# A change to a kernel

A Trainium2 kernel in raw Bass. Each change is traced through the code before it is run; then its result is given, and at the end why.

## The inputs

From the reference program:

~~~python
D_MODEL = 1024
BATCH = 1
SEQ = 4096
DEPTH = 1
D_MIX = D_MODEL
D_POOL = D_MIX // 2
D_MLSTM = D_MIX - D_POOL
POOL_WINDOWS = (2, 4, 8, 16)
N_POOL_GROUPS = len(POOL_WINDOWS)
POOL_GROUP_DIM = D_POOL // N_POOL_GROUPS
N_HEADS = 4
HEAD_DIM = D_MLSTM // N_HEADS
CONV_WIDTH = 4
CHUNK = 128
EPS = 1e-6
OFF_U = 0
OFF_ZP = OFF_U + D_POOL
OFF_Q = OFF_ZP + D_POOL
OFF_K = OFF_Q + D_MLSTM
OFF_V = OFF_K + D_MLSTM
OFF_O = OFF_V + D_MLSTM
OFF_ZM = OFF_O + D_MLSTM
OFF_G = OFF_ZM + D_MLSTM
D_IN_PROJ = OFF_G + 2 * N_HEADS
kernel_name = "hymba_pool_mlstm_adaln_block"
_drawn_inputs = setup_inputs
def setup_inputs(seed: int = 0) -> dict:
    key = jax.random.key(seed)
    ks = jax.random.split(key, 16)
    nrm = jax.random.normal
    f32 = jnp.float32
    x = nrm(ks[0], (BATCH, SEQ, D_MODEL), f32)
    c = nrm(ks[1], (BATCH, D_MODEL), f32)
    norm_g = 1.0 + 0.02 * nrm(ks[2], (DEPTH, D_MODEL), f32)
    w_ada = 0.5 * D_MODEL ** -0.5 * nrm(ks[3], (DEPTH, D_MODEL, 3 * D_MODEL), f32)
    b_ada = 0.01 * nrm(ks[4], (DEPTH, 3 * D_MODEL), f32)
    w_in = D_MODEL ** -0.5 * nrm(ks[5], (DEPTH, D_MODEL, D_IN_PROJ), f32)
    b_igate = 0.1 * nrm(ks[6], (DEPTH, N_HEADS), f32)
    b_fgate = jnp.linspace(3.0, 6.0, N_HEADS, dtype=f32)[None, :] + 0.1 * nrm(ks[7], (DEPTH, N_HEADS), f32)
    b_gates = jnp.concatenate([b_igate, b_fgate], axis=-1)
    conv_w = 0.5 * nrm(ks[8], (DEPTH, CONV_WIDTH, 2 * D_MLSTM), f32)
    conv_b = 0.02 * nrm(ks[9], (DEPTH, 2 * D_MLSTM), f32)
    w_pool = POOL_GROUP_DIM ** -0.5 * nrm(ks[10], (DEPTH, N_POOL_GROUPS, POOL_GROUP_DIM, POOL_GROUP_DIM), f32)
    ls_pool = 1.0 + 0.1 * nrm(ks[11], (DEPTH, D_POOL), f32)
    mh_norm_g = 1.0 + 0.02 * nrm(ks[12], (DEPTH, D_MLSTM), f32)
    w_out = D_MIX ** -0.5 * nrm(ks[13], (DEPTH, D_MIX, D_MODEL), f32)
    final_g = 1.0 + 0.02 * nrm(ks[14], (D_MODEL,), f32)
    return {"x": x, "c": c, "norm_g": norm_g, "w_ada": w_ada, "b_ada": b_ada,
            "w_in": w_in, "b_gates": b_gates, "conv_w": conv_w, "conv_b": conv_b,
            "w_pool": w_pool, "ls_pool": ls_pool, "mh_norm_g": mh_norm_g,
            "w_out": w_out, "final_g": final_g}
def setup_inputs(seed=0):
    import zlib
    import numpy as np
    out = dict(_drawn_inputs(seed))
    spreads = {}
    factors = {'norm_g': 8.0,
     'b_ada': 8.0,
     'conv_b': 64.0,
     'ls_pool': 3.945,
     'mh_norm_g': 64.0,
     'final_g': 8.827,
     'conv_w': 3.968}
    for name, (base, spread) in spreads.items():
        noise = np.random.default_rng([zlib.crc32(name.encode()), seed]).standard_normal(out[name].shape)
        drawn = base * np.exp(spread * noise) if base else spread * noise
        out[name] = __import__('jax').numpy.asarray(drawn.astype(out[name].dtype))
    for name, factor in factors.items():
        out[name] = (out[name] * factor).astype(out[name].dtype)
    return out
~~~

## The kernel

This version passes the check below. Parts that the changes do not touch are left out, as marked.

~~~python
from contextlib import ExitStack
import numpy as np
import concourse.bass as bass
from concourse import mybir
F32 = mybir.dt.float32
F32R = mybir.dt.float32r
BF16 = mybir.dt.bfloat16
ALU = mybir.AluOpType
ACT = mybir.ActivationFunctionType
AX = mybir.AxisListType
P = 128
D = 1024
# ... lines 13 to 16 left out
NC = BLK // P
NH = 4
# ... lines 19 to 77 left out
def build(nc, x, c, norm_g, w_ada, b_ada, w_in, b_gates, conv_w, conv_b, w_pool, ls_pool, mh_norm_g,
# ... lines 79 to 82 left out
    with ExitStack() as ctx:
# ... lines 84 to 97 left out
        w_hi, w_lo = w_split[:, :, 0:512], w_split[:, :, 512:1024]
        wv_hi, wv_lo = w_split[:, :, 0:WV], w_split[:, :, V_LO:V_LO + WV]
        w_kept = nc.dram_tensor("w_kept", [UNITS, P, SLOT], F32, kind="Internal").ap()
        mixp_hi = nc.alloc_sbuf_tensor_at("sb_mixp_hi", [P, NH, BLK], F32R, offset=mixp_at)
        mixp_lo = nc.alloc_sbuf_tensor_at("sb_mixp_lo", [P, NH, BLK], F32R, offset=mixp_at + NH * BLK * 4)
        mixm_hi, mixm_lo = sb("mixm_hi", [P, 2, NH, P], F32R), sb("mixm_lo", [P, 2, NH, P], F32R)
        qT, kT, oz = sb("qT", [P, NH, BLK]), sb("kT", [P, NC, NH, P]), sb("oz", [P, NH, BLK])
        v = sb("v", [P, NC, NH, P + 1])
        shifted = sb("shifted", [P, 2, HALO + BLK])
        acc_cv = sb("acc_cv", [P, HALO + BLK])
        tanh = sb("tanh", [P, BLK])
        halo_qk, halo_u = sb("halo_qk", [P, 8, CW - 1]), sb("halo_u", [P, NH, HALO])
        silu_zp = sb("silu_zp", [P, BLK])
        dmat_q_in = sb("dmat_q_in", [P, 2, NH, P])
        dmat, q_in = dmat_q_in[:, 0, :, :], dmat_q_in[:, 1, :, :]
        k_w = sb("k_w", [P, NH, P])
        hm = sb("hm", [P, NH, P])
        cmem = sb("cmem", [P, NH, P + 1])
        x_in = sb("x_in", [P, 2, D])
        x_res = sb("x_res", [P, 2, D])
        full = [dmat, k_w]
        normed = qT[:, :, :].rearrange("p (a h) n -> p a (h n)", a=2)
        junk = tanh[:, :].bitcast(BF16)
        fg = sb("fg", [P, D])
        wpool = q_in
        cst = sb("cst", [P, K_END])
        warm = sb("warm", [P, NH, 15])
        par = sb("par", [P, C_END])
        gain, shift = sb("gain", [P, KT]), sb("shift", [P, KT])
        silu_c = sb("silu_c", [P, KT])
        mg4_ls2 = sb("mg4_ls2", [P, 2, NH])
        mg4, ls2 = mg4_ls2[:, 0, :], mg4_ls2[:, 1, :]
        bg = sb("bg", [P, 8])
        ones = sb("ones", [P, 1])
        g_pre = sb("g_pre", [P, NC, 8])
        g_abs, g_e, lf = sb("g_abs", [P, 16]), sb("g_e", [P, 16]), sb("lf", [P, 16])
        b_cum = sb("b_cum", [P, 32])
        a_pad, same_row = sb("a_pad", [P, 32]), sb("same_row", [P, P])
        inter_row = silu_zp[0:16, 0:P]
        aT, cmax, mp_diag = silu_zp[0:16, 0:P], silu_zp[0:16, P:2 * P], silu_zp[0:16, 2 * P:2 * P + 16]
        diag = sb("diag", [P, 16])
        m_prev, m_last = sb("m_prev", [P, 20]), sb("m_last", [P, 16])
        mp_col = sb("mp_col", [16, 1])
        m_row = sb("m_row", [P, P])
        m_row_all, inter_row_all = sb("m_row_all", [P, BLK]), sb("inter_row_all", [P, BLK])
        keys_kept = nc.dram_tensor("keys_kept", [BLK, NH, P], F32, kind="Internal").ap()
        hm_kept = nc.dram_tensor("hm_kept", [2, P, BLK], F32, kind="Internal").ap()
        rows_kept = nc.dram_tensor("rows_kept", [2, 16, P], F32, kind="Internal").ap()
        expo = sb("expo", [P, 3, 16])
        den_rden = sb("den_rden", [P, 2, NH])
        den, rden = den_rden[:, 0, :], den_rden[:, 1, :]
        h_sq, h_var, h_rs = sb("h_sq", [P, NH]), sb("h_var", [P, NH]), sb("h_rs", [P, NH])
        x_sq, x_var, x_rs = sb("x_sq", [P, 8]), sb("x_var", [P, 8]), sb("x_rs", [P, 8])
        o_sq, o_var, o_rs = sb("o_sq", [P, 2]), sb("o_var", [P, 2]), sb("o_rs", [P, 2])
        mhalf = sb("mhalf", [P, NH])
        acc = [bank("acc0"), bank("acc1")]
        sco = bank("sco")
        bro = bank("bro")
        num = [bank("num0"), bank("num1")]
        kv = [bank("kv0"), bank("kv1")]
        turned = [num[0], num[1], num[0], num[1], acc[0], acc[1], acc[0], acc[1]]
        v_left = [kv[j // 2][:, 256 * (j % 2):256 * (j % 2) + 256] for j in range(NC)]
        v_right = [sco, bro, num[0], num[1]]
        x_turned_to = [kT[:, 0:2, :, :].rearrange("p c (h b) t -> p (c h) b t", b=2),
                       dmat_q_in[:, :, :, :].rearrange("p a (h b) t -> p (a h) b t", b=2)]
        x_sums_at = [bro[:, 0:NC]] * 3 + [kv[1][:, 384:384 + NC]]
        conv = [acc_cv[:, HALO:], hm[:, :, :].rearrange("p h t -> p (h t)")]
        keys_squared = [conv[1], conv[0], shifted[:, 0, HALO:], shifted[:, 1, HALO:]]
        fold_raw = [dmat[:, :, :].rearrange("p h t -> p (h t)"), x_in[:, 0, 0:512]]
        fold_turned = k_w
        ident, tri, bigm = cst[:, K_ID:K_ID + P], cst[:, K_TRI:K_TRI + P], cst[:, K_BIG:K_BIG + P]
        cst_loaded, par_loaded, misc_loaded = sem("cst_loaded"), sem("par_loaded"), sem("misc_loaded")
        rows_zeroed, mhalf_ready = sem("rows_zeroed"), sem("mhalf_ready")
        fg_loaded = sem("fg_loaded")
        ada_loaded, gate_loaded = [sem(f"ada_loaded{g}") for g in range(8)], [sem(f"gate_loaded{k}") for k in range(KT)]
        modulated = sem("modulated")
        ada_summed, ada_used = sem("ada_summed"), sem("ada_used")
        gate_step, gate_summed = sem("gate_step"), sem("gate_summed")
        wout_loaded = [sem(f"wout_loaded{k}") for k in range(KT)]
        wout_scaled, wout_hi_done, wout_lo_done = sem("wout_scaled"), sem("wout_hi_done"), sem("wout_lo_done")
        w_loaded = [sem(f"w_loaded{i}") for i in range(RING)]
        w_hi_done, w_lo_done, w_used = sem("w_hi_done"), sem("w_lo_done"), sem("w_used")
        wg_loaded = [sem(f"wg_loaded{i}") for i in range(RING)]
        w_kept_done = [sem(f"w_kept_done{i}") for i in range(RING)]
        par_T, par_ready, c_tanh, silu_c_ready = sem("par_T"), sem("par_ready"), sem("c_tanh"), sem("silu_c_ready")
        gate_bc = sem("gate_bc")
        x_loaded = [sem("x_loaded0"), sem("x_loaded1")]
        x_sq_done, x_var_done, x_rs_done, x_scaled = sem("x_sq_done"), sem("x_var_done"), sem("x_rs_done"), sem("x_scaled")
        x_summed, x_turned, same_row_ready = sem("x_summed"), sem("x_turned"), sem("same_row_ready")
        x_T, h_full, h_hi, h_lo = sem("x_T"), sem("h_full"), sem("h_hi"), sem("h_lo")
        g_pre_ready, g_abs_done, g_ln_done, lf_ready = sem("g_pre_ready"), sem("g_abs_done"), sem("g_ln_done"), sem("lf_ready")
        g_exp_done = sem("g_exp_done")
        a_ready, diag_ready, m_ready = sem("a_ready"), sem("diag_ready"), sem("m_ready")
        inter_row_ready, expo_ready, expo_done = sem("inter_row_ready"), sem("expo_ready"), sem("expo_done")
        rows_kept_done = sem("rows_kept_done")
        m_row_loaded, inter_row_loaded = sem("m_row_loaded"), sem("inter_row_loaded")
        m_row_read, q_in_ready = sem("m_row_read"), sem("q_in_ready")
        fold_loaded = [sem("fold_loaded0"), sem("fold_loaded1")]
        fold_T, fold_T_copied, fold_mm = sem("fold_T"), sem("fold_T_copied"), sem("fold_mm")
        fold_hi, fold_lo = sem("fold_hi"), sem("fold_lo")
        fold_kept = [sem("fold_kept0"), sem("fold_kept1")]
        y_ready = sem("y_ready")
        keys_turned, keys_kept_done, keys_loaded = (
            sem("keys_turned"), sem("keys_kept_done"), [sem("keys_loaded0"), sem("keys_loaded1")])
        hm_turned, hm_kept_done, hm_loaded, hm_mixed = (
            sem("hm_turned"), sem("hm_kept_done"), sem("hm_loaded"), sem("hm_mixed"))
        bro_full, bro_free = sem("bro_full"), sem("bro_free")
        sco_full, sco_free = sem("sco_full"), sem("sco_free")
        acc_full = sem("acc_full")
        acc_free = [sem("acc_free0"), sem("acc_free1")]
        v_done, v_copied_act, v_copied_dve = sem("v_done"), sem("v_copied_act"), sem("v_copied_dve")
        shifted_free, conv_done = sem("shifted_free"), sem("conv_done")
        tanh_ready, qk_ready, o_tanh = sem("tanh_ready"), sem("qk_ready"), sem("o_tanh")
        pooled_ready, d_exp, k_w_ready = sem("pooled_ready"), sem("d_exp"), sem("k_w_ready")
        num_done, kv_done, h_ready, c_done = sem("num_done"), sem("kv_done"), sem("h_ready"), sem("c_done")
        h_sq_done, h_var_done, h_rs_done, hm_ready = sem("h_sq_done"), sem("h_var_done"), sem("h_rs_done"), sem("hm_ready")
        y_hi, y_lo, m_hi, m_lo = sem("y_hi"), sem("y_lo"), sem("m_hi"), sem("m_lo")
        res_loaded = [sem("res_loaded0"), sem("res_loaded1")]
        stored = [sem("stored0"), sem("stored1")]
        o_sq_done, o_var_done, o_rs_done, o_ready = (
            sem("o_sq_done"), sem("o_var_done"), sem("o_rs_done"), sem("o_ready"))
        dve_step = sem("dve_step")
        block = ctx.enter_context(nc.Block())
        gate_sum = x_in[:, 1, :]
        w_in_v = w_in[0].rearrange("(k p) n -> p k n", p=P)
        w_ada_v = w_ada[0].rearrange("(k p) n -> p k n", p=P)
        def reach(eng, sem, value):
            if not (isinstance(value, int) and value <= 0):
                eng.wait_ge(sem, value)
        def unit_used(eng, b, m):
# ... lines 228 to 261 left out
        def _(sp):
# ... lines 263 to 357 left out
                sp.wait_ge(ada_used, 8)
                sp.dma_start(wo_raw[:, k, :], w_out[0, P * k:P * k + P, :]).then_inc(wout_loaded[k], 16)
            load_x_first(0)
            load_x_first(1)
            load_ada(0)
            load_ada(1)
            load_x_first(2)
            load_x_first(3)
            load_ada(2)
            load_raw(0)
            load_raw(1)
            load_ada(3)
            load_raw(2)
            load_raw(3)
            load_ada(4)
            load_ada(5)
            load_raw(4)
            load_raw(5)
            load_ada(6)
            load_ada(7)
            load_raw(6)
            load_raw(7)
            for k in range(KT):
                load_gate(k)
            sp.dma_start(bg[:, :], b_gates[0].partition_broadcast(P)).then_inc(misc_loaded, 16)
            sp.dma_start(wpool[:, :, :], w_pool[0].rearrange("g c d -> c g d")).then_inc(misc_loaded, 16)
            sp.dma_start(warm[:, :, :].rearrange("p g n -> p (g n)"), consts[:, K_END:K_END + K_COR]).then_inc(misc_loaded, 16)
            sp.dma_start(fg[:, :], final_g.partition_broadcast(P)).then_inc(fg_loaded, 16)
            def one_block(b, last, first=False, second=False):
                wout_units = {V_UNITS + 2 * k + 8: k for k in range(KT)} if first else {}
                if first:
                    keep_w(0)
                    keep_w(1)
                for m in range(V_UNITS if first else LOW, UNITS):
                    if first:
                        if m - 4 in KEEP_FIRST and m >= TILE_UNITS:
                            keep_w(m - 4)
                        if m - 5 in KEEP_FIRST and V_UNITS + 5 <= m < TILE_UNITS:
                            keep_w(m - 5)
                        if m in RAW_NO:
                            load_raw(m)
                        else:
                            f = U_UNITS.index(m)
                            if before(m) in KEEP_FIRST:
                                kept_wait(before(m))
                            sp.wait_ge(fold_kept[f % 2], 32 * (f // 2 + 1))
                            load_w(b, m)
                        if m - 6 in range(V_UNITS):
                            keep_w(m - 6)
                        if m in (14, 16):
                            load_fold((m - 14) // 2)
                    elif second:
                        if m - 5 in KEEP_SECOND:
                            keep_w(m - 5, 1)
                        if m in KEEP_SECOND:
                            load_raw(m, 1)
                        else:
                            if before(m) in KEEP_SECOND:
                                kept_wait(before(m))
                            load_w(b, m)
                    else:
# ... lines 419 to 428 stand in the diff
                        keep_keys(b, (m - 33) // 2)
                    if m in (41, 45, 49, 53):
                        load_keys(b, (m - 41) // 4)
                    if m in (50, 54):
                        keep_hm(b, (m - 50) // 4)
                    if m in (51, 55):
                        load_hm(b, (m - 51) // 4)
                    if m == 50:
                        load_res(b, 0)
                        load_res(b, 1)
                if first:
                    for m in range(UNITS - 4, UNITS):
                        if m in RAW_NO:
                            keep_w(m)
                    for m in range(UNITS - LOW, UNITS):
                        if m in RAW_NO:
                            kept_wait(m)
                if not last:
                    for m in range(UNITS + 1, UNITS + LOW):
                        load_w(b, m)
                        if m == UNITS + 3:
                            keep_hm(b, 2)
                    load_hm(b, 2)
                    load_x(b + 1, 2)
                    keep_hm(b, 3)
                    load_x(b + 1, 3)
                    load_hm(b, 3)
                    load_w(b, UNITS)
                else:
                    for j in (2, 3):
                        keep_hm(b, j)
                        load_hm(b, j)
                store(b, 0)
                load_res(b, 2)
                store(b, 1)
                load_res(b, 3)
                store(b, 2)
                store(b, 3)
            one_block(0, False, True)
            for b in range(1, NB - 1):
                one_block(b, False, second=b == 1)
            one_block(NB - 1, True)
            for i in range(2):
                sp.wait_ge(stored[i], 16 * 2 * NB)
        @block.tensor
        def _(pe):
            def split3(dst, st_hi, st_lo, mv_hi, mv_lo, start, stop):
                pe.matmul(dst, st_hi, mv_hi, start=start, stop=False)
                pe.matmul(dst, st_hi, mv_lo, start=False, stop=False)
                return pe.matmul(dst, st_lo, mv_hi, start=False, stop=stop)
            def x_sums(nb, c):
                if nb == 1 and c == 0:
                    pe.wait_ge(same_row_ready, 1)
                pe.wait_ge(x_sq_done, nb * NC + (c + 1))
                pe.matmul(x_sums_at[c], same_row[:, :], x_sq[:, NC * (c % 2):NC * (c % 2) + NC], start=True,
                          stop=True).then_inc(x_summed, 1)
            pe.wait_ge(cst_loaded, 16)
            pe.wait_ge(par_loaded, 16 * 7)
            pe.transpose(acc[0][:, 0:P], hm[:, 0, :], ident).then_inc(par_T, 1)
            def ada(s):
                for g in (2 * s, 2 * s + 1):
# ... lines 490 to 510 left out
            def gate_broadcast():
                pe.wait_ge(gate_summed, 1)
                pe.wait_ge(v_copied_act, 1)
                for n in range(KT):
                    dst = kv[n // 4][:, chunk(n % 4)]
                    pe.matmul(dst, col(par, C_BA + 2 * KT + n), ident, start=True, stop=False)
                    last = pe.matmul(dst, col(ones, 0), gate_sum[:, chunk(n)], start=False, stop=True)
                last.then_inc(gate_bc, 1)
            pe.wait_ge(silu_c_ready, 1)
            pe.wait_ge(par_ready, 1)
            def one_block(b, last_block, first=False, second=False):
# ... lines 522 to 593 left out
                def fold_transposed(f):
# ... lines 595 to 599 left out
                    for i in range(4):
                        last = pe.transpose(num[0][:, chunk(i)], fold_raw[f % 2][:, chunk(i)], ident)
                    last.then_inc(fold_T, 1)
                def fold_product(f):
                    pe.wait_ge(fold_T_copied, f + 1)
                    if f:
                        pe.wait_ge(fold_lo, f)
                    for i in range(4):
                        last = pe.matmul(num[1][:, chunk(i)], fold_turned[:, i, :], wpool[:, f // 2, :], start=True, stop=True)
                    last.then_inc(fold_mm, 1)
                for t, (name, i) in enumerate(TILES[:16]):
                    tile(name, i)
                    if t == 3 and first:
                        gate_broadcast()
                    if t == 0:
                        bro_wait(1)
                        pe.wait_ge(lf_ready, b + 1)
                        pe.matmul(bro[:, 0:16], tri, lf[:, :], start=True, stop=True)
                        pe.matmul(bro[:, 16:32], col(ones, 0), lf[:, :], start=True, stop=True).then_inc(bro_full, 1)
                    if t == 2:
                        bro_wait(2)
                        pe.wait_ge(a_ready, b + 1)
                        pe.transpose(bro[0:32, chunk(0)], a_pad[:, :], ident).then_inc(bro_full, 1)
                    if t == 4:
                        bro_wait(3)
                        pe.wait_ge(diag_ready, b + 1)
                        pe.matmul(bro[:, 0:16], col(ones, 0), diag[:, :], start=True, stop=True).then_inc(bro_full, 1)
                    if t == 6:
                        bro_wait(4)
                        pe.wait_ge(m_ready, b + 1)
                        pe.transpose(bro[:, chunk(0)], m_row[:, :], ident).then_inc(bro_full, 1)
                    if first and 0 <= t - FOLD_TILE - 1 < 2 * NH:
                        fold_product(t - FOLD_TILE - 1)
                    if first and 0 <= t - FOLD_TILE < 2 * NH:
                        fold_transposed(t - FOLD_TILE)
                def heads_to_scores(j):
                    if j == 0:
                        pe.wait_ge(qk_ready, b * 8 + 8)
                        pe.wait_ge(v_copied_act, b + 1)
                        pe.wait_ge(v_copied_dve, b + 1)
                    reach(pe, sco_free, b * S_USES + SCO["qk", j])
                    for h in range(NH):
                        last = pe.matmul(sco[:, chunk(h)], kT[:, j, h, :], qT[:, h, chunk(j)], start=True, stop=True)
                    last.then_inc(sco_full, 1)
                def numerator_and_update(j):
                    if first and j == 0:
                        pe.wait_ge(fold_lo, 2 * NH)
                    pe.wait_ge(sco_free, b * S_USES + (SCO["qk", j] + 1))
                    pe.wait_ge(q_in_ready, b * NC + (j + 1))
                    reach(pe, h_ready, b * NC + j)
                    for h in range(NH):
                        dst = num[h // 2][:, 129 * (h % 2):129 * (h % 2) + 129]
                        pe.matmul(dst, dmat[:, h, :], v[:, j, h, :], start=True, stop=False)
                        last = pe.matmul(dst, q_in[:, h, :], cmem[:, h, :], start=False, stop=True)
                    last.then_inc(num_done, 1)
                    pe.wait_ge(k_w_ready, b * NC + (j + 1))
                    if first and j == 0:
                        pe.wait_ge(wout_scaled, KT)
                    for h in range(NH):
                        last = pe.matmul(kv[h // 2][:, 129 * (h % 2):129 * (h % 2) + 129], k_w[:, h, :], v[:, j, h, :],
                                         start=True, stop=True)
                    last.then_inc(kv_done, 1)
# ... lines 662 to 671 stand in the diff
                    if first and i == 0:
                        pe.wait_ge(wout_lo_done, KT)
                    if i % 2 == 0:
                        pe.wait_ge(m_lo, b * NC + (j + 1))
                    for h in range(NH):
                        split3(dst[:, :], mixm_hi[:, j % 2, h, :], mixm_lo[:, j % 2, h, :],
                               wo_hi[:, NH + h, cols], wo_lo[:, NH + h, cols], h == 0, False)
                def out_p(i):
                    j, cols = i // 2, slice(512 * (i % 2), 512 * (i % 2) + 512)
                    dst = acc[TASK["out", i] % 2]
                    if i == 0:
                        pe.wait_ge(y_lo, b * NH + NH)
                    for g in range(NH):
                        last = split3(dst[:, :], mixp_hi[:, g, chunk(j)], mixp_lo[:, g, chunk(j)],
                                      wo_hi[:, g, cols], wo_lo[:, g, cols], False, g == NH - 1)
                    last.then_inc(acc_full, 1)
                out_m(0)
                out_m(1)
# ... lines 690 to 698 stand in the diff
            one_block(NB - 1, True)
        @block.scalar
        def _(act):
            def split_w(m, b=0):
                if m not in (RAW_NO if b == 0 else KEEP_SECOND):
                    return
                act.wait_ge(w_loaded[slot(m)], 16 * (b * SLOT_LOADS[slot(m)] + RANK[m] + 1))
                if m < V_UNITS:
                    act.wait_ge(wg_loaded[m], 16)
                hi, lo = halves(m)
                act.activation(w_split[:, slot(m), hi], w_raw[:, slot(m), lo], ACT.Copy).then_inc(w_hi_done, 1)
            def square_first(c):
                act.wait_ge(x_loaded[c % 2], x_count(0, c))
                act.activation(junk, (x_in, x_res)[c // 2][:, c % 2, :], ACT.Square,
                               accum_out=x_sq[:, c % 2:c % 2 + 1]).then_inc(x_sq_done, 1)
            def x_blocks(c):
                return x_in[:, c % 2, :].rearrange("p (k j n) -> p j k n", k=KT, j=NC)
            def prep_sq(nb, c):
                act.wait_ge(x_loaded[c % 2], x_count(nb, c))
                for j in range(NC):
                    at = NC * (c % 2) + j
                    last = act.activation(junk[:, 256 * j:256 * j + 256].rearrange("p (k n) -> p k n", n=32), x_blocks(c)[:, j, :, :],
                                          ACT.Square, accum_out=x_sq[:, at:at + 1])
                last.then_inc(x_sq_done, 1)
            def prep_scale(nb, c):
                act.wait_ge(x_rs_done, nb * NC + (c + 1))
                for j in range(NC):
                    at = NC * (c % 2) + j
                    last = act.activation(x_blocks(c)[:, j, :, :], x_blocks(c)[:, j, :, :], ACT.Copy, scale=x_rs[:, at:at + 1])
                last.then_inc(x_scaled, 1)
            def prep_hi(nb, p):
                act.wait_ge(h_full, nb * PREPS + (p + 1))
                act.activation(hT_part(hT_hi, p // 2, p % 2), four_k(p // 2, p % 2), ACT.Copy).then_inc(h_hi, 1)
            act.wait_ge(par_ready, 1)
            act.activation(tanh[:, 0:KT], par[:, C_C:C_C + KT], ACT.Tanh, scale=0.5).then_inc(c_tanh, 1)
            act.wait_ge(silu_c_ready, 1)
            def scale_first(c):
                act.wait_ge(x_rs_done, c + 1)
                src = (x_in, x_res)[c // 2][:, c % 2, :]
                act.activation(src, src, ACT.Copy, scale=x_rs[:, c % 2:c % 2 + 1]).then_inc(x_scaled, 1)
            def hi_first(i):
                c, half = i % NC, i // NC
                act.wait_ge(h_full, i + 1)
                act.activation(hT_hi[:, 4 * half:4 * half + 4, chunk(c)], full[i % 2][:, :, :], ACT.Copy).then_inc(h_hi, 1)
            for half in range(2):
                for c in (2 * half, 2 * half + 1):
                    reach(act, x_sq_done, c)
                    square_first(c)
                for c in (2 * half, 2 * half + 1):
                    scale_first(c)
            for m in range(4):
                split_w(m)
            for i in range(PREPS):
                if i in (2, 3, 4, 5):
                    split_w(i + 2)
                hi_first(i)
            def wout_high(k):
                act.wait_ge(wout_scaled, k + 1)
                act.activation(wo_hi[:, k, :], wo_raw[:, k, :], ACT.Copy).then_inc(wout_hi_done, 1)
            def one_block(b, last_block, first=False, second=False):
                def acc_wait(name, i):
# ... lines 760 to 773 left out
                def v_copy(n):
                    return act.activation(v[:, 2 * n:2 * n + 2, 0:2, 0:P],
                                          kv[n][:, :].rearrange("p (j h d) -> p j h d", h=2, d=P), ACT.Copy)
# ... lines 777 to 806 left out
                def fold_turn(f):
                    act.wait_ge(fold_T, f + 1)
# ... lines 809 to 904 left out
                for j in range(NC):
# ... lines 906 to 933 left out
                    if j >= 2 and not last_block:
# ... lines 935 to 942 left out
                    if j == 3 and not last_block:
# ... lines 944 to 946 left out
                def out_sq(j):
                    t = TASK["out", 2 * j + 1]
                    act.wait_ge(acc_free[t % 2], b * (TASKS // 2) + (t // 2 + 1))
                    if j == 0 and not last_block:
# ... lines 951 to 953 left out
                    elif j == 1 and not last_block:
# ... lines 955 to 960 left out
                if not last_block:
                    prep_scale(b + 1, 1)
                squares(3)
                if not last_block:
                    act.wait_ge(h_sq_done, b * NC + NC)
                    prep_sq(b + 1, 2)
                for i in range(8):
                    if i in (0, 2, 4) and not last_block:
# ... lines 969 to 974 left out
                    if i == 1 and not last_block:
                        act.wait_ge(o_sq_done, b * NC + 1)
                        prep_sq(b + 1, 3)
                    if i in (1, 3) and not last_block:
                        prep_scale(b + 1, i // 2 + 2)
                    if i == 5 and not last_block:
# ... lines 981 to 987 left out
        def _(pool):
# ... lines 989 to 1022 left out
            def one_block(b, last_block, first=False, second=False):
# ... lines 1024 to 1031 left out
                for j in range(NC):
# ... lines 1033 to 1035 left out
                    if j == 3 and not last_block:
# ... lines 1037 to 1040 left out
                if not last_block:
                    x_rsqrt(b + 1, 1)
                h_rsqrt(3)
                for i in range(8):
                    if i in (0, 2, 4) and not last_block:
                        prep_lo(b + 1, i)
                        prep_lo(b + 1, i + 1)
                    if i in (1, 3) and not last_block:
# ... lines 1049 to 1052 left out
                    if i == 5 and not last_block:
# ... lines 1054 to 1060 left out
        def _(dve):
# ... lines 1062 to 1079 left out
            def prep_var(nb, c):
                in_turn()
                dve.wait_ge(x_summed, (nb - 1) * NC + (c + 1))
                V.tensor_scalar(x_var[:, NC * (c % 2):NC * (c % 2) + NC], x_sums_at[c], 1.0 / D, EPS, ALU.mult,
                                ALU.add).then_inc(x_var_done, 1)
                did(x_var_done, nb * NC + (c + 1))
            def prep_turn(nb, c):
                in_turn()
                dve.wait_ge(x_scaled, nb * NC + (c + 1))
                reach(dve, h_lo, nb * PREPS + 2 * (c - 2) + 2)
                V.transpose(x_turned_to[c % 2].rearrange("p a b t -> p (a b) t") if c % 2 else x_turned_to[0],
                            x_in[:, c % 2, :]).then_inc(x_turned, 1)
                did(x_turned, (nb - 1) * NC + (c + 1))
# ... lines 1093 to 1188 left out
            def wout_scale(k):
                in_turn()
                dve.wait_ge(gate_bc, 1)
                dve.wait_ge(wout_loaded[k], 16)
                for n in range(2):
                    s = slice(512 * n, 512 * n + 512)
                    last = V.tensor_tensor(wo_raw[:, k, s], wo_raw[:, k, s], kv[n][:, :], ALU.mult)
# ... lines 1196 to 1212 left out
            def one_block(b, last_block, first=False):
# ... lines 1214 to 1228 left out
                def gates_read():
# ... lines 1230 to 1236 left out
                    V.tensor_copy(v[:, 0, 2:4, 0:P], sco[:, 0:256].rearrange("p (h d) -> p h d", d=P)).then_inc(sco_free, 1)
                    V.tensor_copy(v[:, 1, 2:4, 0:P], bro[:, 0:256].rearrange("p (h d) -> p h d", d=P)).then_inc(bro_free, 1)
# ... lines 1239 to 1246 left out
                def log_gates():
                    in_turn()
                    bro_read(1)
                    V.tensor_copy(b_cum[:, :], bro[:, 0:32]).then_inc(bro_free, 1)
# ... lines 1251 to 1254 left out
                def running_max():
                    in_turn()
                    bro_read(2)
                    V.tensor_copy(aT, bro[0:16, chunk(0)]).then_inc(bro_free, 1)
# ... lines 1259 to 1263 left out
                def maxima():
                    in_turn()
                    bro_read(3)
                    for j in range(NC):
                        s, n = slice(NH * j, NH * j + NH), slice(NH * j + NH, NH * j + 2 * NH)
                        step(V.tensor_tensor(m_last[:, s], m_prev[:, s], bro[:, s], ALU.max))
# ... lines 1270 to 1285 left out
                def exponents():
                    in_turn()
                    bro_read(4)
                    V.tensor_tensor(expo[:, 0, :], b_cum[:, 0:16], bro[:, 0:16], ALU.add).then_inc(bro_free, 1)
# ... lines 1290 to 1382 left out
                def update_c(j):
                    in_turn()
                    dve.wait_ge(kv_done, b * NC + (j + 1))
                    for h in range(NH):
                        last = V.scalar_tensor_tensor(cmem[:, h, :], cmem[:, h, :], expo[:, 2, NH * j + h:NH * j + h + 1],
                                                      kv[h // 2][:, 129 * (h % 2):129 * (h % 2) + 129], ALU.mult, ALU.add)
# ... lines 1389 to 1409 left out
                def y_low(g):
                    in_turn()
                    dve.wait_ge(y_hi, b * NH + (g + 1))
                    V.tensor_tensor(mixp_lo[:, g, :], silu_zp[:, :], mixp_hi[:, g, :].bitcast(F32),
                                    ALU.subtract).then_inc(y_lo, 1)
                    did(y_lo, b * NH + (g + 1))
                def m_mixed(j):
                    in_turn()
                    dve.wait_ge(hm_loaded, 64 * (b * NC + (j + 1)))
                    V.tensor_tensor(oz[:, :, chunk(j)], kT[:, j, :, :], oz[:, :, chunk(j)], ALU.mult).then_inc(hm_mixed, 1)
                    did(hm_mixed, b * NC + (j + 1))
                def m_low(j):
                    in_turn()
                    dve.wait_ge(m_hi, b * NC + (j + 1))
                    V.tensor_tensor(mixm_lo[:, j % 2, :, :], oz[:, :, chunk(j)], mixm_hi[:, j % 2, :, :].bitcast(F32),
                                    ALU.subtract).then_inc(m_lo, 1)
                    did(m_lo, b * NC + (j + 1))
                def windows(g):
                    sh, levels = shifted[:, 0, :], g + 1
                    in_turn()
                    step(V.tensor_copy(sh[:, 0:HALO], halo_u[:, g, :]))
                    t = TASK["u", g]
                    dve.wait_ge(acc_free[t % 2], b * (TASKS // 2) + (t // 2 + 1))
                    src = sh
                    for n in range(levels):
                        dst, lo, by = (shifted[:, 1, :], acc_cv[:, :])[n % 2], 2 ** (n + 1) - 1, 2 ** n
                        in_turn()
                        step(V.tensor_tensor(dst[:, lo:], src[:, lo:], src[:, lo - by:HALO + BLK - by], ALU.add))
                        src = dst
                    in_turn()
                    step(V.tensor_tensor(src[:, HALO:HALO + 15], src[:, HALO:HALO + 15], warm[:, g, :], ALU.mult))
                    step(V.tensor_copy(halo_u[:, g, :], sh[:, BLK:]))
                    in_turn()
                    V.scalar_tensor_tensor(acc_cv[:, HALO:], src[:, HALO:], 1.0 / WINDOWS[g], sh[:, HALO:], ALU.mult,
                                           ALU.subtract).then_inc(pooled_ready, 1)
                    did(pooled_ready, b * NH + (g + 1))
                dve.wait_ge(expo_done, b + 1)
                for j in range(NC):
                    if j > 0:
                        heads(j - 1)
                    in_turn()
                    dve.wait_ge(m_row_loaded, 16 * (b * NC + (j + 1)))
                    V.tensor_tensor(dmat[:, :, :], m_row_all[:, :].rearrange("p (h t) -> p h t", t=P),
                                    bigm.unsqueeze(1).broadcast_to([P, NH, P]), ALU.add).then_inc(m_row_read, 1)
                    did(m_row_read, b * NC + (j + 1))
                    if j > 0:
                        update_c(j - 1)
                        head_var(j - 1)
                    if j > 1:
                        m_mixed(j - 2)
                    in_turn()
                    dve.wait_ge(sco_full, b * SCO_FULLS + SCO["qk", j])
                    dve.wait_ge(d_exp, b * NC + (j + 1))
                    V.scalar_tensor_tensor(dmat[:, :, :].rearrange("p h t -> p (h t)"), sco[:, :], QK_SCALE,
                                           dmat[:, :, :].rearrange("p h t -> p (h t)"), ALU.mult,
                                           ALU.mult).then_inc(sco_free, 1)
                    did(sco_free, b * S_USES + (SCO["qk", j] + 1))
                    in_turn()
                    dve.wait_ge(inter_row_loaded, 16 * (b * NC + (j + 1)))
                    V.scalar_tensor_tensor(q_in[:, :, :], qT[:, :, chunk(j)], QK_SCALE,
                                           inter_row_all[:, :].rearrange("p (h t) -> p h t", t=P), ALU.mult,
                                           ALU.mult).then_inc(q_in_ready, 1)
# ... lines 1472 to 1479 stand in the diff
                    did(k_w_ready, b * NC + (j + 1))
                    if j > 0:
                        head_turn(j - 1)
                        y_low(j - 1)
# ... lines 1484 to 1489 stand in the diff
                    src, free = acc_wait("zp", j)
                    dve.wait_ge(tanh_ready, b * TANHS + (17 + j))
                    V.scalar_tensor_tensor(silu_zp[:, :], tanh[:, :], 1.0, src[:, :], ALU.add, ALU.mult).then_inc(free, 1)
                    did(free, b * (TASKS // 2) + (TASK["zp", j] // 2 + 1))
                    y_mixed(j)
                def add_residual(i):
                    j, s = i // 2, slice(512 * (i % 2), 512 * (i % 2) + 512)
                    in_turn()
                    src, free = acc_wait("out", i)
                    if i % 2 == 0:
                        dve.wait_ge(res_loaded[j % 2], 16 * (b * 2 + (j // 2 + 1)))
                    V.tensor_tensor(x_res[:, j % 2, s], src[:, :], x_res[:, j % 2, s], ALU.add).then_inc(free, 1)
                    did(free, b * (TASKS // 2) + (TASK["out", i] // 2 + 1))
                def out_var(j):
                    s = slice(j % 2, j % 2 + 1)
                    in_turn()
                    dve.wait_ge(o_sq_done, b * NC + (j + 1))
                    V.tensor_scalar(o_var[:, s], o_sq[:, s], 1.0 / D, EPS, ALU.mult, ALU.add).then_inc(o_var_done, 1)
                    did(o_var_done, b * NC + (j + 1))
                def out_norm(j):
                    in_turn()
                    dve.wait_ge(o_rs_done, b * NC + (j + 1))
                    reach(dve, stored[j % 2], 16 * (b * 2 + j // 2))
                    V.scalar_tensor_tensor(normed[:, j % 2, :], x_res[:, j % 2, :], o_rs[:, j % 2:j % 2 + 1], fg[:, :],
                                           ALU.mult, ALU.mult).then_inc(o_ready, 1)
                    did(o_ready, b * NC + (j + 1))
                if first:
                    in_turn()
# ... lines 1518 to 1543 stand in the diff
                        prep_full(b + 1, 6)
# ... lines 1545 to 1550 stand in the diff
                        prep_turn(b + 1, i // 2 + 1)
                out_norm(3)
                assert count[0] == DVE_STEPS + first, count[0]
            one_block(0, False, True)
            for b in range(1, NB - 1):
                one_block(b, False)
            one_block(NB - 1, True)
INPUTS = ("x", "c", "norm_g", "w_ada", "b_ada", "w_in", "b_gates", "conv_w", "conv_b", "w_pool", "ls_pool",
          "mh_norm_g", "w_out", "final_g")
def constants():
    s, t = np.arange(P)[:, None], np.arange(P)[None, :]
    cor = [w / np.minimum(np.arange(1, 16), w) for w in WINDOWS]
    parts = [np.eye(P), s <= t, np.where(s > t, BIG, 0.0), np.tile(np.concatenate(cor), (P, 1))]
    return np.concatenate([np.asarray(a, np.float32) for a in parts], axis=1)
def kernel(**inputs):
    import concourse.bacc as bacc
    from concourse.bass_utils import run_bass_kernel_spmd
    nc = bacc.Bacc("TRN2", target_bir_lowering=False, num_devices=1, dynamic_dma_scratch_size=64)
    arrays = {name: np.ascontiguousarray(inputs[name]) for name in INPUTS}
    arrays["consts"] = constants()
    args = [nc.dram_tensor(n, a.shape, mybir.dt.from_np(a.dtype), kind="ExternalInput").ap() for n, a in arrays.items()]
    out = nc.dram_tensor("out", arrays["x"].shape, F32, kind="ExternalOutput").ap()
    build(nc, *args, out)
    r = run_bass_kernel_spmd(nc, [arrays], core_ids=[0])
    return r.results[0]["out"]
~~~

## The check

Each version is built for the chip and then run in the instruction-level simulator with its race detector on. The run must end, and the outputs must be finite and agree with the reference within bounds. A version can fail by a data race, a semaphore race, a deadlock, NaN or inf, wrong values, a read of memory that it has not written, or a refusal by the build. The simulator fills memory that was never written with NaN and refuses most reads of bytes that still belong to an earlier tile.

## Change 1, to the kernel above

~~~diff
--- before.py
+++ after.py
@@ -419,10 +419,10 @@
                         load_w(b, m)
                     if m in wout_units:
                         load_wout(wout_units[m])
-                    if m == 46 and first:
-                        sp.wait_ge(gate_bc, 1)
-                        sp.wait_ge(fold_T, 2 * NH)
-                    if m == (46 if first else 42) and not last:
+                    if m == (43 if first else 20) and not last:
+                        if first:
+                            sp.wait_ge(gate_bc, 1)
+                            sp.wait_ge(fold_T, 2 * NH)
                         load_x(b + 1, 0)
                         load_x(b + 1, 1)
                     if m in (33, 35, 37, 39):
@@ -662,10 +662,12 @@
                 for j in range(NC):
                     heads_to_scores(j)
                     tile("u", j)
+                    if j == 3 and not last_block:
+                        x_sums(b + 1, 0)
                     tile("zp", j)
                     numerator_and_update(j)
-                    if j >= 2 and not last_block:
-                        x_sums(b + 1, j - 2)
+                    if j == 3 and not last_block:
+                        x_sums(b + 1, 1)
                 def out_m(i):
                     j, cols = i // 2, slice(512 * (i % 2), 512 * (i % 2) + 512)
                     dst = acc_wait("out", i)
@@ -690,9 +692,9 @@
                 for i in range(8):
                     if i > 1:
                         out_m(i)
+                    if i in (2, 4) and not last_block:
+                        x_sums(b + 1, i // 2 + 1)
                     out_p(i)
-                    if i in (1, 3) and not last_block:
-                        x_sums(b + 1, i // 2 + 2)
             one_block(0, False, True)
             for b in range(1, NB - 1):
                 one_block(b, False, second=b == 1)
@@ -1472,8 +1474,6 @@
                     did(q_in_ready, b * NC + (j + 1))
                     if j > 0:
                         head_norm(j - 1)
-                    if j == 3 and not last_block:
-                        prep_var(b + 1, 0)
                     in_turn()
                     dve.wait_ge(keys_loaded[j % 2], 16 * (b * 2 + (j // 2 + 1)))
                     V.tensor_tensor(k_w[:, :, :], kT[:, j - 1, :, :] if j else k_w[:, :, :], rows(expo[:, 1, NH * j:NH * j + NH]), ALU.mult).then_inc(k_w_ready, 1)
@@ -1484,6 +1484,8 @@
                     if j == 0:
                         dve.wait_ge(keys_kept_done, 256 * (b + 1))
                     windows(j)
+                    if j == 3 and not last_block:
+                        prep_var(b + 1, 0)
                     if j == 2:
                         m_low(0)
                     in_turn()
@@ -1518,26 +1520,25 @@
                     step(V.memset(warm[:, :, :], 1.0))
                 if not last_block:
                     prep_var(b + 1, 1)
+                if not last_block:
                     prep_turn(b + 1, 0)
+                y_low(3)
                 heads(3)
-                y_low(3)
                 update_c(3)
                 head_var(3)
                 m_mixed(2)
                 m_low(1)
                 head_norm(3)
                 head_turn(3)
-                if not last_block:
-                    prep_turn(b + 1, 1)
                 for i in range(8):
                     add_residual(i)
+                    if i == 0 and not last_block:
+                        prep_turn(b + 1, 1)
                     if i in (0, 2, 4) and not last_block:
                         prep_full(b + 1, i)
                         prep_full(b + 1, i + 1)
                     if i in (2, 4, 6):
                         out_norm(i // 2 - 1)
-                    if i in (1, 3) and not last_block:
-                        prep_var(b + 1, i // 2 + 2)
                     if i % 2:
                         out_var(i // 2)
                     if i == 5 and not last_block:
@@ -1545,6 +1546,8 @@
                         prep_full(b + 1, 7)
                     if i in (1, 3):
                         m_low(2 + i // 2)
+                    if i in (1, 3) and not last_block:
+                        prep_var(b + 1, i // 2 + 2)
                     if i == 2:
                         m_mixed(3)
                     if i in (2, 4) and not last_block:
~~~

### Trace

1. Hunks, in order.
 - SP: `load_x(b + 1, 0)` and `load_x(b + 1, 1)` move from m == 42 to 20 (46 to 43 in the first block). The `gate_bc` and `fold_T` waits move with them. Buffer: `x_in`.
 - PE, j loop: `x_sums(b + 1, 0)` moves from the end of j = 2 to j = 3 between `tile("u", 3)` and `tile("zp", 3)`. `x_sums(b + 1, 1)` stays after `numerator_and_update(3)`. Bank: `bro`.
 - PE, out loop: `x_sums` 2 and 3 move from after `out_p(1)`, `out_p(3)` to between `out_m` and `out_p` of i = 2 and 4. Banks: `bro` and `kv[1]`.
 - DVE, j = 3: `prep_var(b + 1, 0)` moves from before `k_w` to after `windows(3)`.
 - DVE tail: `y_low(3)` goes before `heads(3)`, `prep_turn(b + 1, 1)` goes after `add_residual(0)`, and `prep_var` 2 and 3 go after `out_var` and `m_low`.

2. Early load, b ≥ 1. Does the DMA at m = 20 overwrite an `x_in` still being read? The previous contents are chunks 2 and 3 of block b. Their last reader is `prep_turn(b, 3)` at DVE i = 4 of block b-1. SP reaches block b only after `store(b - 1, 3)`, whose body is left out, but it stores the result of `out_norm(3)`, which DVE issues after that turn under `in_turn`. The printed uses of `x_in` within a later block are `x_blocks` and `prep_turn` only; `fold_raw[1]` and `gate_sum` belong to the first block. No reader remains. The waits inside `load_x` are left out, but any on the previous chunks' turns are already met by then.

3. Early load, first block. `gate_sum` is `x_in[:, 1, :]`, last read by `gate_broadcast`, which ends in `.then_inc(gate_bc, 1)`. `fold_raw[1]` is `x_in[:, 0, 0:512]`, last read by the eighth `fold_transposed`, `.then_inc(fold_T, 1)`. Both waits still precede the loads, `fold_T` with value 2 * NH = 8, so the bytes are free.

4. Can SP hang at m = 43 on `fold_T` 8? `fold_product` runs to t = FOLD_TILE + 8 ≤ 15, so the eighth transpose is at t ≤ 14. With eight V units and two units a tile, which fits the printed range up to 55, that needs units up to 37, already loaded. Units 44 and 45 are u units that wait for the fold anyway; the first raw unit newly delayed is 46. Unit 46 belongs to a `zp` tile, which PE reads in the j loop, after the transpose. No engine needs 46 before fold 7, as far as the printed lines show.

5. `x_sums(0)` and `prep_var(0)`. PE at j = 3 waits `x_sq_done` nb*4+1, produced by ScalarE's `j >= 2` part at j = 2. That part does not need PE's zp tile 3. DVE then waits `x_summed` after `windows(3)`, and PE issues that sum directly after u tile 3, without needing DVE's zp 3. No cycle. `same_row_ready` is still waited for at nb == 1, c == 0.

6. The delicate place: `x_sums_at` gives chunks 0 and 1 the same `bro[:, 0:NC]`. Formerly `prep_var(0)` preceded `k_w_ready`, which `numerator_and_update(3)` waits for, so the read came before `x_sums(1)`. Now `prep_var(0)` comes after `k_w`, so that order is gone. Do `sco_free`, `q_in_ready` or `h_ready` replace it? All of them are signalled before `windows(3)`, so no.

7. The remaining wait is `x_sq_done` nb*4+2, from `prep_sq(b + 1, 1)`. It writes `junk`, which is `tanh[:, :].bitcast(BF16)`: 4 × 256 bf16 = 2048 bytes, the whole of `tanh`. DVE's `silu_zp` operation at j = 3 reads `tanh`. ScalarE's tanh for zp lies in the part of the body run for every j, before the `j >= 2` part, so the overwrite follows tanh 3. The starting version runs free of races, so the unchanged ScalarE lines must hold the overwrite until that DVE read is over; the exact line is left out.

8. DVE runs `prep_var(0)` before that `silu_zp`, with `in_turn()` between. The chain is therefore: `prep_var(0)` read, `silu_zp`, `prep_sq(1)`, `x_sq_done`, `x_sums(1)`. The bank is ordered, now through ScalarE.

9. `x_sums(2)` writes `bro` again after `prep_var(1)`. It waits for `prep_sq(2)`, which follows `prep_scale(b + 1, 1)`, whose `x_rs_done` comes from `x_var` of chunk 1. That also protects `x_sq`. `x_sums(3)` goes to `kv[1]` columns 384 to 387; `update_c(3)` read columns 0 to 257 before `add_residual(2)`, which `out_m(4)` needs, so no conflict in that bank.

10. `y_low(3)` before `heads(3)`: does `y_hi` 4 depend on `heads(3)`? `y_mixed(3)` is already issued. On ScalarE the visible code after the j loop has `squares(3)`; the hidden lines 981-987 fit two `prep_hi` calls, four lines of block calls and a decorator. The split of y 3 therefore most plausibly sits ahead of `squares(3)`. What precedes it there, such as `prep_scale(0)`, needs only `prep_var(0)`, already done.

11. `prep_turn(1)` after `add_residual(0)`. SP's `load_x(b + 1, 3)` needs this turn and stands before `load_hm(b, 3)`. `add_residual(0)` needs `out_p(0)`: `m_lo` 1, `y_lo` 4, and `res_loaded` from m = 50. None needs SP past `load_x(3)`; `m_mixed(3)`, which does, is at i = 2. The turn writes `dmat_q_in` after `heads(3)` has seen the numerator, and before `prep_full(0)`.

12. `prep_var(2)` after `m_low(2)`, at i = 1. If ScalarE made `m_hi` 3 after `prep_scale(2)`, this would be a cycle. Lines 969-974 precede `prep_scale` in the same iteration and have room for it; 981-987 are filled as counted. `m_mixed(2)` is before the loop. PE's `x_sums(2)` follows `out_m(2)`, which needs `add_residual(0)` and `m_low(1)`, both past. At i = 3, `prep_var(3)` needs `out_m(4)`: `add_residual(2)` and `m_low(2)`, both past; `m_low(3)` needs `m_mixed(3)` from i = 2. Both complete.

13. Counts. `prep_var`, `prep_turn` and `y_low` use `did`, not `step`, so `count[0] == DVE_STEPS + first` holds. `x_var_done` and `x_turned` still rise in chunk order. The split `if not last_block` changes nothing.

14. Weighing. No fault follows from the printed lines. The riskiest access is `x_sums(1)` overwriting `bro[:, 0:4]`; it is closed by `pe.wait_ge(x_sq_done, nb * NC + (c + 1))` through the reuse of `tanh` as `junk`. Residual doubt lies in the hidden ScalarE order (a race there, or a deadlock at `y_low(3)`). The forecast is a pass.

Verdict before the run: it passes the check (chance of passing: 82 in 100).

### Result

The version failed with a data race.

~~~text
PsumBankConflict: PSUM bank conflict (core 0): DVE READ(ps_bro) and the earlier PE WRITE(ps_bro) both use PSUM bank 3, partitions 0-31, and nothing orders them: the earlier instruction is PE instruction #1016 and engine DVE is only synchronized with PE instructions through #979.
Prior Instruction I-3090 :  PE Matmult wait:S[x_sq_done]>=6 out=[dt.float32@ps_bro_set:[[512, 128], [1, 4]]] in=[dt.float32@sb_x_sq_set+4:[[8, 128], [1, 4]], dt.float32@sb_same_row_set:[[128, 128], [1, 128]]] start_tensor_calc=True stop_tensor_calc=True tile_size=(128, 128) tile_position=(0, 0)  update:S[x_summed]++1
Current Instruction I-15138 : DVE TensorScalarPtr wait:S[x_summed]>=1 out=[dt.float32@sb_x_var_set:[[8, 128], [1, 4]]] in=[dt.float32@ps_bro_set:[[512, 128], [1, 4]], 0.0009765625, 0.000001] op0=AluOpType.mult reverse0=False op1=AluOpType.add reverse1=False apply_transpose=False is_tensor_scalar_addr=False is_scalar_tensor_tensor=False is_tensor_tensor_scan=False negate_second_output=False  update:S[x_var_done]++1
~~~

## Trying a fix

PE instruction #1016 waits for `x_sq_done` >= 6 = 1 * 4 + 2, so it is `x_sums(1, 1)`. It writes `bro[:, 0:NC]`, bank 3, before the DVE read of `prep_var(1, 0)`, which waits only for `x_summed` >= 1; DVE is synchronized through PE #979. Both chunks share those columns. Moving `prep_var(b + 1, 0)` after `k_w_ready` removed the order that `numerator_and_update(3)` gave, as step 6 saw. Steps 7 and 8 replaced it with a chain through `tanh`; the run refutes it: `prep_sq(1, 1)` finished before that read, likely because it stands ahead of the last tanh. One repair is to hold chunk 1's sum until chunk 0's is read. `x_var_done` counts that read, so PE's wait keeps every move. Chunk 2 is held through `x_rs_done`; chunk 3 uses `kv[1]`.

~~~diff
--- before.py
+++ after.py
@@ -481,4 +481,6 @@
                     pe.wait_ge(same_row_ready, 1)
                 pe.wait_ge(x_sq_done, nb * NC + (c + 1))
+                if c == 1:
+                    pe.wait_ge(x_var_done, nb * NC + 1)
                 pe.matmul(x_sums_at[c], same_row[:, :], x_sq[:, NC * (c % 2):NC * (c % 2) + NC], start=True,
                           stop=True).then_inc(x_summed, 1)
~~~

`prep_var(nb, 0)` raises `x_var_done` to nb * NC + 1, 5 for nb = 1, so the second sum now follows the read. A cycle is unlikely: before that read DVE needs `windows(3)` and the first sum, whose PE work precedes the new wait. No count changes. The remaining risk is a second fault hidden behind this one, in the moved `y_low(3)`, `prep_turn(b + 1, 1)` or `prep_var` 2 and 3, which depend on ScalarE lines left out. Chance of passing: 82 in 100.

The patched version passed the check.

The pass confirms the cause: with the second sum held until `prep_var(b + 1, 0)` has read `bro`, the race is gone and nothing hidden behind it failed (the patched version was not run on a chip). The patch cures the fault and keeps every move. PE gives up running that sum, and the work queued behind it, ahead of the read. Chunk 2's order through `x_rs_done` rests partly on left-out lines.

## Why change 1 failed

The rule is in the message and in the Trainium skill's PSUM page: accesses by two engines to one bank and quadrant must be ordered. Before the change, `pe.wait_ge(k_w_ready, b * NC + (j + 1))` gave that order, because DVE issued `prep_var(b + 1, 0)` ahead of the product that raises `k_w_ready`. A chip could be harmed too, depending on timing: a collision, or chunk 0 normalised with chunk 1's sums.

The trace in hindsight. Step 6 found the place: "so that order is gone". Steps 7 and 8 then closed it wrongly with "the unchanged ScalarE lines must hold the overwrite until that DVE read is over". That rested on step 7's "so the overwrite follows tanh 3", which no printed line shows. The first run contradicts it: the second sum, and so the squares of `prep_sq(1, 1)`, came before DVE reached the `silu_zp` operation of j = 3. A race-free `tanh` equally allows the squares before that tanh is written, once the `silu_zp` operation of j = 2 has read `tanh`, and then nothing ties them to `prep_var(0)`.

The left-out ScalarE lines decide whether another order remains, so the printed code could not prove the race. It sufficed to withhold the pass: two chunks in one `bro` slot, the `k_w_ready` guard lost, and only `x_sq_done` left on the second write, a semaphore that reports squares and not the read of `bro`. Step 14 carried the error on.

Steps 4, 10 and 12 also lean on guessed contents of unseen lines. The patched version keeps those moves and runs to the end, so their deadlock doubts are settled for the simulator only. The race detector's pass agrees with step 9's ordering for chunk 2.

To carry over. When a read of a reused buffer, in PSUM or SBUF, is moved later on its engine, list every semaphore that the engine raises between its old and new place: a wait on one of these (here `k_w_ready`) may have been the next writer's only order. Another order may take its place, but only one that the code shows, not one guessed from another buffer being free of races.
